# Overlap of the first chunk's output projection, modulation-row spreads and last recurrence block with the end of chunk 0's attention

A Trainium2 kernel in raw Bass, reviewed for correctness before it was run.

## The reference

~~~python
import jax, jax.numpy as jnp
from jax import lax
import numpy as np
D_MODEL = 1024
BATCH = 1
SEQ = 1024
DEPTH = 1
CTX_LEN = 256
GRID_W = 64
D_MIX = D_MODEL
HEAD_DIM = 64
D_ATTN = D_MIX // 2
N_Q_HEADS = D_ATTN // HEAD_DIM
N_KV_HEADS = 2
Q_PER_KV = N_Q_HEADS // N_KV_HEADS
D_KV = N_KV_HEADS * HEAD_DIM
D_LRU = D_MIX - D_ATTN
LRU_BLOCKS = 8
LRU_BLOCK = D_LRU // LRU_BLOCKS
CONV_W = 4
CONV_PAD_LEFT = 2
RG_C = 8.0
ROPE_THETA = 10000.0
ROPE_FREQS = HEAD_DIM // 4
Q_BLOCK = 128
D_IN = D_ATTN + 2 * D_KV + 2 * D_LRU
PEER_HEADS = 8
PEER_NKEYS = 128
PEER_N = PEER_NKEYS * PEER_NKEYS
PEER_DKEY = 256
PEER_TOPK = 16
PEER_CHUNK = 128
N_MOD = 6
EPS = 1e-6
kernel_name = "hybrid_rglru_gqa_peer_prefix_dit"
def rmsnorm(x, g):
    x32 = x.astype(jnp.float32)
    y = x32 * lax.rsqrt(jnp.mean(x32 * x32, axis=-1, keepdims=True) + EPS)
    return (y * g.astype(jnp.float32)).astype(x.dtype)
def modulate(h, shift, scale):
    return h * (1.0 + scale) + shift
def split_heads(t, n):
    return t.reshape(t.shape[:-1] + (n, HEAD_DIM))
def group_q(q):
    return q.reshape(q.shape[:2] + (N_KV_HEADS, Q_PER_KV, HEAD_DIM))
def axial_rope(x, row, col):
    inv = ROPE_THETA ** (-jnp.arange(ROPE_FREQS, dtype=jnp.float32) / ROPE_FREQS)
    ang = jnp.stack([row.astype(jnp.float32)[:, None] * inv,
                     col.astype(jnp.float32)[:, None] * inv], axis=1)
    cos = jnp.cos(ang)[None, :, None].astype(x.dtype)
    sin = jnp.sin(ang)[None, :, None].astype(x.dtype)
    xp = x.reshape(x.shape[:-1] + (2, 2, ROPE_FREQS))
    x1, x2 = xp[..., 0, :], xp[..., 1, :]
    out = jnp.stack([x1 * cos - x2 * sin, x1 * sin + x2 * cos], axis=-2)
    return out.reshape(x.shape)
def attend(q, k, v):
    s = jnp.einsum('bqkgd,bskd->bkgqs', q, k).astype(jnp.float32) * (HEAD_DIM ** -0.5)
    p = jax.nn.softmax(s, axis=-1).astype(v.dtype)
    return jnp.einsum('bkgqs,bskd->bqkgd', p, v)
def latent_attention(q, k_all, v_all):
    B, T = q.shape[:2]
    nb = T // Q_BLOCK
    qb = jnp.moveaxis(q.reshape(B, nb, Q_BLOCK, N_KV_HEADS, Q_PER_KV, HEAD_DIM), 1, 0)
    ob = lax.map(lambda qq: attend(qq, k_all, v_all), qb)
    return jnp.moveaxis(ob, 0, 1).reshape(B, T, D_ATTN)
def dwconv(x, w, b):
    T = x.shape[1]
    xp = jnp.pad(x, ((0, 0), (CONV_PAD_LEFT, CONV_W - 1 - CONV_PAD_LEFT), (0, 0)))
    return sum(xp[:, j:j + T] * w[j] for j in range(CONV_W)) + b
def rglru_coeffs(x, wa, ba, wi, bi, lam):
    xb = x.reshape(x.shape[:2] + (LRU_BLOCKS, LRU_BLOCK))
    r = jax.nn.sigmoid(jnp.einsum('btni,nij->btnj', xb, wa).reshape(x.shape) + ba)
    i = jax.nn.sigmoid(jnp.einsum('btni,nij->btnj', xb, wi).reshape(x.shape) + bi)
    log_a = -RG_C * r.astype(jnp.float32) * jax.nn.softplus(-lam.astype(jnp.float32))
    a = jnp.exp(log_a)
    b = jnp.sqrt(jnp.maximum(-jnp.expm1(2.0 * log_a), 0.0)) * (i * x).astype(jnp.float32)
    return a, b
def linear_scan(a, b, reverse):
    def combine(l, r):
        return l[0] * r[0], r[0] * l[1] + r[1]
    return lax.associative_scan(combine, (a, b), axis=1, reverse=reverse)[1]
def rglru_bidir(xc, xl, wa, ba, wi, bi, lam):
    yc, yl = 0.0, 0.0
    for d, reverse in ((0, False), (1, True)):
        ac, bc = rglru_coeffs(xc, wa[d], ba[d], wi[d], bi[d], lam[d])
        hc = linear_scan(ac, bc, reverse)
        h0 = hc[:, 0] if reverse else hc[:, -1]
        al, bl = rglru_coeffs(xl, wa[d], ba[d], wi[d], bi[d], lam[d])
        edge = -1 if reverse else 0
        bl = bl.at[:, edge].add(al[:, edge] * h0)
        hl = linear_scan(al, bl, reverse)
        yc = yc + hc
        yl = yl + hl
    return yc.astype(xc.dtype), yl.astype(xl.dtype)
def peer(h, wq, subkeys, u, v):
    shp = h.shape
    chunks = h.reshape(-1, PEER_CHUNK, D_MODEL)
    def one(xc):
        q = (xc @ wq).reshape(PEER_CHUNK, PEER_HEADS, 2, PEER_DKEY // 2)
        s = jnp.einsum('nhpd,hpkd->nhpk', q, subkeys).astype(jnp.float32)
        s1, i1 = lax.top_k(s[:, :, 0], PEER_TOPK)
        s2, i2 = lax.top_k(s[:, :, 1], PEER_TOPK)
        cand_s = (s1[..., :, None] + s2[..., None, :]).reshape(PEER_CHUNK, PEER_HEADS, PEER_TOPK * PEER_TOPK)
        cand_i = (i1[..., :, None] * PEER_NKEYS + i2[..., None, :]).reshape(PEER_CHUNK, PEER_HEADS, PEER_TOPK * PEER_TOPK)
        top_s, pos = lax.top_k(cand_s, PEER_TOPK)
        idx = jnp.take_along_axis(cand_i, pos, axis=-1)
        g = jax.nn.softmax(top_s, axis=-1).astype(xc.dtype)
        act = jax.nn.gelu(jnp.einsum('nhkd,nd->nhk', u[idx], xc))
        return jnp.einsum('nhk,nhkd->nd', g * act, v[idx])
    return lax.map(one, chunks).reshape(shp)
def setup_inputs(seed: int = 0) -> dict:
    key = jax.random.key(seed)
    ks = jax.random.split(key, 26)
    f32 = jnp.float32
    def nrm(k, shape, scale):
        return jax.random.normal(k, shape, f32) * scale
    def gain(k, n):
        return 1.0 + 0.02 * jax.random.normal(k, (DEPTH, n), f32)
    a0 = jax.random.uniform(ks[25], (DEPTH, 2, D_LRU), f32, 0.9, 0.999)
    rg_lambda = jnp.log(a0) - jnp.log1p(-a0)
    return {
        "x": nrm(ks[0], (BATCH, SEQ, D_MODEL), 1.0),
        "c": nrm(ks[1], (BATCH, D_MODEL), 1.0),
        "ctx": nrm(ks[2], (BATCH, CTX_LEN, D_MODEL), 1.0),
        "c_ctx": nrm(ks[3], (D_MODEL,), 1.0),
        "w_mod": nrm(ks[4], (DEPTH, D_MODEL, N_MOD * D_MODEL), 0.5 * D_MODEL ** -0.5),
        "b_mod": nrm(ks[5], (DEPTH, N_MOD * D_MODEL), 0.01),
        "g_pre_mix": gain(ks[6], D_MODEL),
        "g_post_mix": gain(ks[7], D_MODEL),
        "g_pre_ffn": gain(ks[8], D_MODEL),
        "g_post_ffn": gain(ks[9], D_MODEL),
        "w_in": nrm(ks[10], (DEPTH, D_MODEL, D_IN), D_MODEL ** -0.5),
        "q_norm_g": gain(ks[11], HEAD_DIM),
        "k_norm_g": gain(ks[12], HEAD_DIM),
        "conv_w": nrm(ks[13], (DEPTH, CONV_W, D_LRU), CONV_W ** -0.5),
        "conv_b": nrm(ks[14], (DEPTH, D_LRU), 0.01),
        "rg_wa": nrm(ks[15], (DEPTH, 2, LRU_BLOCKS, LRU_BLOCK, LRU_BLOCK), LRU_BLOCK ** -0.5),
        "rg_ba": nrm(ks[16], (DEPTH, 2, D_LRU), 0.01),
        "rg_wi": nrm(ks[17], (DEPTH, 2, LRU_BLOCKS, LRU_BLOCK, LRU_BLOCK), LRU_BLOCK ** -0.5),
        "rg_bi": nrm(ks[18], (DEPTH, 2, D_LRU), 0.01),
        "rg_lambda": rg_lambda,
        "w_out": nrm(ks[19], (DEPTH, D_MIX, D_MODEL), D_MIX ** -0.5),
        "peer_wq": nrm(ks[20], (DEPTH, D_MODEL, PEER_HEADS * PEER_DKEY), D_MODEL ** -0.5),
        "peer_subkeys": nrm(ks[21], (DEPTH, PEER_HEADS, 2, PEER_NKEYS, PEER_DKEY // 2), (PEER_DKEY // 2) ** -0.5),
        "peer_u": nrm(ks[22], (DEPTH, PEER_N, D_MODEL), D_MODEL ** -0.5),
        "peer_v": nrm(ks[23], (DEPTH, PEER_N, D_MODEL), D_MODEL ** -0.5),
    }
def reference(x, c, ctx, c_ctx, w_mod, b_mod, g_pre_mix, g_post_mix, g_pre_ffn, g_post_ffn,
              w_in, q_norm_g, k_norm_g, conv_w, conv_b, rg_wa, rg_ba, rg_wi, rg_bi, rg_lambda,
              w_out, peer_wq, peer_subkeys, peer_u, peer_v):
    B, T, _ = x.shape
    C = ctx.shape[1]
    ROWS = T // GRID_W
    row = jnp.repeat(jnp.arange(ROWS, dtype=jnp.int32), GRID_W)
    col = jnp.tile(jnp.arange(GRID_W, dtype=jnp.int32), ROWS)
    silu_c = jax.nn.silu(c)
    silu_cc = jax.nn.silu(c_ctx)
    cuts = [D_ATTN, D_ATTN + D_KV, D_ATTN + 2 * D_KV, D_ATTN + 2 * D_KV + D_LRU]
    for l in range(DEPTH):
        last = l == DEPTH - 1
        mod_x = (silu_c @ w_mod[l] + b_mod[l]).reshape(B, N_MOD, 1, D_MODEL)
        mod_c = (silu_cc @ w_mod[l] + b_mod[l]).reshape(N_MOD, 1, D_MODEL)
        sh1, sc1, g1, sh2, sc2, g2 = (mod_x[:, i] for i in range(N_MOD))
        csh1, csc1, cg1, csh2, csc2, cg2 = (mod_c[i] for i in range(N_MOD))
        px = modulate(rmsnorm(x, g_pre_mix[l]), sh1, sc1) @ w_in[l]
        pc = modulate(rmsnorm(ctx, g_pre_mix[l]), csh1, csc1) @ w_in[l]
        qx, kx, vx, lx, zx = jnp.split(px, cuts, axis=-1)
        qc, kc, vc, lc, zc = jnp.split(pc, cuts, axis=-1)
        qx = axial_rope(rmsnorm(split_heads(qx, N_Q_HEADS), q_norm_g[l]), row, col)
        kx = axial_rope(rmsnorm(split_heads(kx, N_KV_HEADS), k_norm_g[l]), row, col)
        kc = rmsnorm(split_heads(kc, N_KV_HEADS), k_norm_g[l])
        vc = split_heads(vc, N_KV_HEADS)
        k_all = jnp.concatenate([kc, kx], axis=1)
        v_all = jnp.concatenate([vc, split_heads(vx, N_KV_HEADS)], axis=1)
        attn_x = latent_attention(group_q(qx), k_all, v_all)
        yc, yl = rglru_bidir(dwconv(lc, conv_w[l], conv_b[l]), dwconv(lx, conv_w[l], conv_b[l]),
                             rg_wa[l], rg_ba[l], rg_wi[l], rg_bi[l], rg_lambda[l])
        lru_x = yl * jax.nn.gelu(zx)
        mix_x = jnp.concatenate([attn_x, lru_x], axis=-1) @ w_out[l]
        x_mid = x + g1 * rmsnorm(mix_x, g_post_mix[l])
        if not last:
            qc = rmsnorm(split_heads(qc, N_Q_HEADS), q_norm_g[l])
            attn_c = attend(group_q(qc), kc, vc).reshape(B, C, D_ATTN)
            lru_c = yc * jax.nn.gelu(zc)
            mix_c = jnp.concatenate([attn_c, lru_c], axis=-1) @ w_out[l]
            ctx = ctx + cg1 * rmsnorm(mix_c, g_post_mix[l])
            hc2 = modulate(rmsnorm(ctx, g_pre_ffn[l]), csh2, csc2)
            ctx = ctx + cg2 * rmsnorm(peer(hc2, peer_wq[l], peer_subkeys[l], peer_u[l], peer_v[l]), g_post_ffn[l])
        hx2 = modulate(rmsnorm(x_mid, g_pre_ffn[l]), sh2, sc2)
        ffn_x = peer(hx2, peer_wq[l], peer_subkeys[l], peer_u[l], peer_v[l])
        x = x_mid + g2 * rmsnorm(ffn_x, g_post_ffn[l])
    return x
_drawn_inputs = setup_inputs
def setup_inputs(seed=0):
    import zlib
    import numpy as np
    out = dict(_drawn_inputs(seed))
    spreads = {}
    factors = {'g_post_ffn': 8.0, 'q_norm_g': 8.0, 'k_norm_g': 8.0, 'rg_ba': 8.0, 'rg_bi': 6.926}
    for name, (base, spread) in spreads.items():
        noise = np.random.default_rng([zlib.crc32(name.encode()), seed]).standard_normal(out[name].shape)
        drawn = base * np.exp(spread * noise) if base else spread * noise
        out[name] = __import__('jax').numpy.asarray(drawn.astype(out[name].dtype))
    for name, factor in factors.items():
        out[name] = (out[name] * factor).astype(out[name].dtype)
    return out
~~~

## The kernel before

This version passed the check below.

Parts that the change does not touch are left out, as marked.

~~~python
from contextlib import ExitStack
import numpy as np
import concourse.bass as bass
from concourse import mybir
ALU = mybir.AluOpType
ACT = mybir.ActivationFunctionType
AX = mybir.AxisListType.X
F32 = mybir.dt.float32
U32 = mybir.dt.uint32
P = 128
D = 1024
KT = D // P
SEQ, CTX = 1024, 256
GRID_W = 64
NX, NC_ = SEQ // P, CTX // P
NTOK = NX + NC_
HD = 64
NQ, NKV = 8, 2
D_ATTN = NQ * HD
D_KV = NKV * HD
D_LRU = 512
LF = D_LRU // P
D_IN = D_ATTN + 2 * D_KV + 2 * D_LRU
QKV = D_ATTN + 2 * D_KV
CONV_W, PADL = 4, 2
GAP = 3
XLW = PADL + CTX + GAP + SEQ + 1
LW = CTX + GAP + SEQ
RG_C = 8.0
KEYS = CTX + SEQ
PH, NK, DK = 8, 128, 128
TOPK = 16
WIDE, NARROW = 4, 4
FULL = WIDE * TOPK
PAIRS = FULL + (TOPK - WIDE) * NARROW
SLOTS = PH * TOPK
HALF_SLOTS = SLOTS // 2
RING = 8
QUADS, QP = 4, 32
SELS = 8
EPS = 1e-6
NEG = -3.0e38
GELU_C, GELU_K = 0.044715, 0.7978845608028654
ATT_T = 3 * NQ
STRIDE = 2 * SLOTS
LEAD, TAIL = 60, 4
RUN = 4
MIXED = 3 * (SLOTS - TAIL - LEAD)
IDX_CUT = 32
G2_AT, TURN = 30, 56
HEAD_EVERY, FIRST_T = 4, 3
OUT_AT, ROWS_AT, HXT_AT, Q_AT = 35, 43, 46, 48
QT_AT, S_AT = (56, 61), (58, 63)
COLS_AHEAD = 8
IN_LOOP = (2, 5, 8, 8)
IN_FIRST = (11, 11, 11, 7)
MIX_AT, XM_AT = 83, 88
# ... lines 58 to 71 left out
def layer(nc, t):
    with ExitStack() as ctx:
        def sb(name, shape, dt=F32):
            return ctx.enter_context(nc.sbuf_tensor(name, shape, dt))
        def sem(name):
            return ctx.enter_context(nc.semaphore(name))
        ident = sb("ident", [P, P])
        wbig = sb("wbig", [P, KT * 2048])
        KVL, ZQ = KT * (2 * D_KV + D_LRU), KT * 512
# ... lines 81 to 88 left out
        rows = sb("rows", [P, D])
        G1, A2, B2, G2 = (32 * i for i in range(4))
        one_a2 = sb("one_a2", [P, 1])
        modc = sb("modc", [P, 4, KT])
        gcol = sb("gcol", [P, KT])
# ... lines 94 to 101 left out
        ARENA = 28752
# ... lines 103 to 113 left out
        XL = view(LF * XLW, LF, XLW)
        Z = view(LF * SEQ, LF, SEQ)
# ... lines 116 to 159 left out
        ATT_AT = ARENA - 4096
# ... lines 161 to 165 left out
        qc = view(4 * P, 4, P)
        lc = view(4 * P, 4, P)
        att = view(4 * P, 4, P)
        at[0] = 0
        wo = view(KT * D, KT, D)
        ring = view(RING * D, RING, D)
        xm_new, xm_next, xm_cur, hx_new = (view(D) for _ in range(4))
        mix = pr[:, 0:D]
        sq = pT.rearrange("p t n -> p (t n)")[:, 0:D]
# ... lines 175 to 197 left out
        psum = ctx.enter_context(nc.psum_tensor("psum", [P, 8 * 512], F32))
# ... lines 199 to 224 left out
        q_scr = nc.dram_tensor("q_scr", (NX, P, 4 * P), F32, kind="Internal").ap()
        l_scr = nc.dram_tensor("l_scr", (LF, P, SEQ), F32, kind="Internal").ap()
        S = {n: sem(n) for n in (
            "consts_made", "vec_chain", "act_chain", "pool_chain", "c_loaded", "bmod_loaded", "gcol_loaded",
            "gains_loaded", "wm_loaded0", "wm_loaded1", "wm_loaded2", "wm_loaded3", "wm_used", "sub_loaded",
            "rows_ready", "acc_zeroed", "acc_loaded", "staged_in0", "staged_in1", "mod_summed", "mod_rows", "mod_out",
            "silu_ready", "tanh_c", "g1_ready", "a2_ready", "b2_ready", "g2_ready",
            "modT_ready", "row_out", "modc_ready", "kvl_loaded", "w_q_loaded", "w_z_loaded", "x_loaded", "x_sq",
            "x_var", "x_sd", "xn_ready", "xT_first", "xT_ready", "hT_vec", "hT_act", "qkv_ready", "lru_ready",
            "z_ready", "lz_out", "qk_sq", "qk_var", "qk_sd", "rot_ready", "qkT_ready", "q_staged",
            "ff_free", "s_used", "k_staged", "q_stored", "tab_loaded", "lruw_loaded", "bd_zeroed", "bd_loaded",
            "xl_padded", "conv_done", "gates_r", "gates_i", "r_out", "i_out", "lru_a", "lru_m", "lru_i", "lru_s",
            "lru_free", "lru_out", "lc_first", "lru_stored0", "lru_stored1", "z_sq", "z_tanh", "z_in", "z_done", "lam_abs", "lam_exp",
            "lruk_ready", "wq_loaded", "wq_last", "wo_loaded",
            "q_loaded", "l_loaded", "xc_loaded", "scores_ready", "negmax_ready", "probs_ready", "probs_normed",
            "pt_ready", "pt_out", "pv_ready", "att_ready", "out_half", "mix_sq", "mix_var", "mix_sd",
            "xm_ready", "xm_sq", "xm_var", "xm_sd", "hx_ready", "hxT_ready", "hxT_out", "q_ready",
            "q_out", "qT_ready", "qT_out", "qT_first", "qT_moved", "s_first", "s_ready",  "gate_in", "gate_exp",
            "top_passed", "idx_ready", "xm_moved", "idx_taken", "idxT_ready", "idxT_copied", "idxT_taken", "hot_made", "u_opened",
# ... lines 244 to 253 left out
        def _(sp):
# ... lines 255 to 282 left out
            sp.wait_ge(S["rows_ready"], 1)
            for g, name in ((G1, "g_post_mix"), (A2, "g_pre_ffn"), (G2, "g_post_ffn")):
                sp.dma_start(rows[g:g + 1, :], t[name]).then_inc(S["gains_loaded"], 16)
            sp.wait_ge(S["bd_zeroed"], 1)
# ... lines 287 to 308 left out
            def store_l(f):
                sp.wait_ge(S["lru_out"], f + 1)
                sp.dma_start(l_scr[f], hf(f)[:, CTX + GAP:LW]).then_inc(S["lru_stored%d" % (f % 2)], 16)
            wqv = t["wq"].rearrange("(t p) n -> p t n", p=P)
# ... lines 313 to 321 left out
            sp.wait_ge(S["lru_i"], 2 * LF)
            sp.dma_start(wo, t["w_out"].rearrange("(t p) n -> p t n", p=P)).then_inc(S["wo_loaded"], 16)
            store_l(LF - 1)
            def load_front(n):
                sp.wait_ge(S["scores_ready"], NQ * n)
                sp.dma_start(qc, q_scr[bass.ds(n, 1)].rearrange("o p (j c) -> (o p) j c", j=4))\
                    .then_inc(S["q_loaded"], 16)
                sp.wait_ge(S["out_half"], 2 * n)
                sp.dma_start(lc, l_scr[:, :, bass.ds(n * P, P)].rearrange("f p c -> p f c"))\
                    .then_inc(S["l_loaded"], 16)
            def load_x(n):
                wait(sp, "xm_moved", n)
                sp.dma_start(xm_new, t["xin"][bass.ds(n + NC_, 1)].rearrange("o p d -> (o p) d"))\
                    .then_inc(S["xc_loaded"], 16)
            def store(c):
# ... lines 337 to 358 left out
        def _(pool):
# ... lines 360 to 368 left out
            nc.gpsimd.memset(bd, 0.0).then_inc(S["bd_zeroed"], 1)
            ch.link(nc.gpsimd.memset(one_a2[:, :], 0.0))
            ch.link(nc.gpsimd.memset(one_a2[A2:A2 + 1, :], 1.0))
            nc.gpsimd.memset(rows[:, :], 1.0).then_inc(S["rows_ready"], 1)
            pool.wait_ge(S["wm_used"], 1)
# ... lines 374 to 468 left out
        def _(act):
            ch = Chain(act, S["act_chain"])
            A = nc.scalar.activation
            act.wait_ge(S["c_loaded"], 32)
            A(csil, ccol, ACT.Tanh, scale=0.5).then_inc(S["tanh_c"], 1)
            def x_norm(m):
# ... lines 475 to 477 left out
                act.wait_ge(S["x_var"], m + 1)
                A(small[:, 2:4], small[:, 2:4], ACT.Sqrt).then_inc(S["x_sd"], 1)
            def x_mod(m, latent):
                sc_, sh_ = (0, 1) if latent else (2, 3)
# ... lines 482 to 486 left out
            def pair(m, latent, more):
                lo = 0 if latent else D_ATTN
                for tt in range(2):
# ... lines 490 to 493 left out
                    act.wait_ge(S["qk_var"], n + 1)
                    A(small[:, 16 + lo // HD:26], small[:, 16 + lo // HD:26], ACT.Sqrt).then_inc(S["qk_sd"], 1)
                    if tt and latent and more:
                        x_mod(m + 1, True)
# ... lines 498 to 547 left out
            def gate_i(k):
                d = k % 2
                act.wait_ge(S["gates_i"], k + 1)
                A(ti[d], psum[:, 0:LW], ACT.Tanh, scale=0.5, bias=lrub[:, d, 1, k // 2:k // 2 + 1])\
                    .then_inc(S["i_out"], 1)
            x_norm(0)
            act.wait_ge(S["modc_ready"], 1)
# ... lines 555 to 565 left out
            def lru_roots():
                ch.sync()
                for d in range(2):
                    A(bv[d], bv[d], ACT.Sqrt, scale=0.25).then_inc(S["lru_s"], 1)
            def probs(n, h):
                a, b = 44 + h % 2, 46 + h % 2
                act.wait_ge(S["negmax_ready"], n * NQ + h + 1)
                wait(act, "pt_ready", n * ATT_T + 3 * h)
                A(pr, psum[:, score_at(n):score_at(n) + KEYS], ACT.Exp, scale=HD ** -0.5, bias=small[:, a:a + 1],
                  accum_out=small[:, b:b + 1]).then_inc(S["probs_ready"], 1)
            def attention(n, early, cols):
                probs(n, 0)
                for h in range(NQ):
                    for g in range(3):
                        l, k = 3 * h + g, 4 if g < 2 else 2
                        cols(HEAD_EVERY * h + FIRST_T + g)
                        act.wait_ge(S["pt_ready"], n * ATT_T + l + 1)
                        A(pT[:, 4 * g:4 * g + k, :], bank(3 + l % 2 if early else 3)[:, 0:k * P], ACT.Copy)\
                            .then_inc(S["pt_out"], 1)
                    if h + 1 < NQ:
                        probs(n, h + 1)
                    cols(HEAD_EVERY * h + FIRST_T + 3)
                    act.wait_ge(S["pv_ready"], n * NQ + h + 1)
                    o = 64 * (h % 2)
                    pv = bank(5)[0:64, 128 * (h % 2):128 * (h % 2) + 128] if early else bank(3)[0:64, 0:P]
                    A(att[o:o + 64, h // 2, :], pv, ACT.Copy).then_inc(S["att_ready"], 1)
            def post(n, cols):
                cols(OUT_AT + 6)
                act.wait_ge(S["out_half"], 2 * n + 2)
                A(sq, psum[:, 0:D], ACT.Square, accum_out=small[:, 48:49]).then_inc(S["mix_sq"], 1)
                A(mix, psum[:, 0:D], ACT.Copy)
                act.wait_ge(S["mix_var"], n + 1)
                A(small[:, 49:50], small[:, 49:50], ACT.Sqrt).then_inc(S["mix_sd"], 1)
                cols(ROWS_AT)
                act.wait_ge(S["xm_ready"], n + 1)
                A(sq, xm_new, ACT.Square, accum_out=small[:, 48:49]).then_inc(S["xm_sq"], 1)
                act.wait_ge(S["xm_var"], n + 1)
                A(small[:, 49:50], small[:, 49:50], ACT.Sqrt).then_inc(S["xm_sd"], 1)
                cols(HXT_AT)
                act.wait_ge(S["hxT_ready"], n + 1)
                if n >= 3:
                    act.wait_ge(S["ff_free"], n - 1)
                A(hxT, bank(2, 2).rearrange("p (t n) -> p t n", t=KT), ACT.Copy).then_inc(S["hxT_out"], 1)
                def move_q(i):
                    cols(Q_AT + 3 * i + 3)
                    act.wait_ge(S["q_ready"], 4 * n + i + 1)
                    A(q_tok[:, 512 * (i % 2):512 * (i % 2) + 512], bank(i), ACT.Copy).then_inc(S["q_out"], 1)
                def move_qT(u):
                    cols(QT_AT[u])
                    act.wait_ge(S["qT_ready"], 2 * n + u - 1)
                    if u:
                        act.wait_ge(S["s_ready"], 2 * n + 1)
                    A(q_T, bank(2 * u, 2).rearrange("p (t n) -> p t n", t=8), ACT.Copy).then_inc(S["qT_out"], 1)
                if n == 0:
                    for i in range(4):
# ... lines 621 to 651 left out
            def root(c):
                act.wait_ge(S["ffn_var"], c + 1)
                A(small[:, 53:54], small[:, 53:54], ACT.Sqrt).then_inc(S["ffn_sd"], 1)
            def gelu(c):
                act.wait_ge(S["gelu_in"], c + 1)
# ... lines 657 to 672 left out
            def move_pv(h):
                o = 64 * (h % 2)
                act.wait_ge(S["pv_ready"], h + 1)
                A(att[o:o + 64, h // 2, :], first_pv(h), ACT.Copy).then_inc(S["att_ready"], 1)
            act.wait_ge(S["rot_ready"], NTOK)
            gate_r(1)
# ... lines 679 to 686 left out
                lru_clamp(f)
                if f:
                    move_pv(a - 1)
                lru_roots()
                gate_r(a + 2)
                for g in range(3):
                    move_pT(a, g)
                gate_a(a + 2)
                gate_i(a + 2)
                probs(0, a + 1)
                gate_r(a + 3)
                move_pv(a)
                gate_a(a + 3)
                for g in range(3):
                    move_pT(a + 1, g)
                gate_i(a + 3)
                probs(0, a + 2)
            lru_clamp(LF - 1)
            move_pv(NQ - 3)
            lru_roots()
            for h in (NQ - 2, NQ - 1):
                for g in range(3):
                    move_pT(h, g)
                if h + 1 < NQ:
                    probs(0, h + 1)
                move_pv(h)
            act.wait_ge(S["lru_out"], LF)
            post(0, none)
            gates(0)
            attention(1, True, none)
            post(1, none)
            act.wait_ge(S["hot_made"], 1)
            gelu(0)
            move_weights(0)
            columns(0, 0, LEAD)
            gates(1)
            for k in range(NX - 2):
                made = [LEAD]
                def cols(b):
                    hi = min(LEAD + b // RUN * RUN + COLS_AHEAD, SLOTS)
                    columns(k, made[0], hi)
                    made[0] = max(made[0], hi)
                cols(0)
                attention(k + 2, False, cols)
                post(k + 2, cols)
                cols(SLOTS)
                lead(k + 1, 2 * k + 6)
                gates(k + 2)
            columns(NX - 2, LEAD, SLOTS)
            lead(NX - 1, 2 * NX)
            columns(NX - 1, LEAD, SLOTS)
            move_sum(NX - 1)
            square_sum(NX - 1, 2 * NX)
            root(NX - 1)
        @block.vector
        def _(dve):
            ch = Chain(dve, S["vec_chain"])
            V = nc.vector
# ... lines 745 to 767 left out
            def pair(m, latent, more):
                h0 = 0 if latent else NQ
                lo = h0 * HD
                for tt in range(2):
# ... lines 772 to 787 left out
                    wait(dve, "qkT_ready", n)
                    parts = [(1, NQ, 10)] + ([(0, 0, NQ)] if latent else [])
                    for i, a, b in parts:
                        k_ = b - a
# ... lines 792 to 833 left out
                    if tt == 0 and not more:
                        dve.wait_ge(S["mod_rows"], 1)
                        dve.wait_ge(S["gains_loaded"], 48)
                        V.scalar_tensor_tensor(rows[:, :], bank(2, 2), one_a2[:, 0:1], rows[:, :],
                                               ALU.add, ALU.mult).then_inc(S["mod_out"], 1)
                if latent:
# ... lines 840 to 849 left out
            def lru_in(k):
                f, d = k // 2, k % 2
                dve.wait_ge(S["lru_a"], k + 1)
                V.scalar_tensor_tensor(bv[d], bv[d], 1.0, tr[d], ALU.add, ALU.mult).then_inc(S["lru_m"], 1)
                dve.wait_ge(S["i_out"], k + 1)
                V.scalar_tensor_tensor(ti[d], ti[d], 1.0, cu(f), ALU.add, ALU.mult).then_inc(S["lru_i"], 1)
            def conv(f):
# ... lines 857 to 909 left out
            lx = slice(CTX + GAP, LW)
            def lru_scan(s):
                f, d = s // 2, s % 2
                a_, b_ = av[d], bv[d]
# ... lines 914 to 932 left out
            def join(f):
                y, g = hf(f)[:, lx], Z[:, f, :]
                if f == LF - 1:
                    ch.link(V.tensor_tensor(lc[:, f, :], y[:, 0:P], hb[:, CTX + GAP:CTX + GAP + P], ALU.add))
                    ch.link(V.scalar_tensor_tensor(lc[:, f, :], lc[:, f, :], 0.5, g[:, 0:P], ALU.mult, ALU.mult))
                    dve.sem_inc(S["lc_first"], 1)
                ch.link(V.tensor_tensor(y, y, hb[:, lx], ALU.add))
                if f < LF - 1:
                    ch.link(V.scalar_tensor_tensor(lc[:, f, :], y[:, 0:P], 0.5, g[:, 0:P], ALU.mult, ALU.mult))
                    dve.sem_inc(S["lc_first"], 1)
                ch.link(V.scalar_tensor_tensor(y, y, 0.5, g, ALU.mult, ALU.mult))
                dve.sem_inc(S["lru_out"], 1)
            def negmax(n, h):
                a = 44 + h % 2
                dve.wait_ge(S["scores_ready"], n * NQ + h + 1)
                ch.link(V.tensor_reduce(small[:, a:a + 1], psum[:, score_at(n):score_at(n) + KEYS], AX, ALU.max))
                V.tensor_scalar(small[:, a:a + 1], small[:, a:a + 1], -HD ** -0.5, None, ALU.mult)\
                    .then_inc(S["negmax_ready"], 1)
            def normalise(n, h):
                b = 46 + h % 2
                dve.wait_ge(S["probs_ready"], n * NQ + h + 1)
                ch.link(V.reciprocal(small[:, b:b + 1], small[:, b:b + 1]))
                V.tensor_scalar(pr, pr, small[:, b:b + 1], None, ALU.mult).then_inc(S["probs_normed"], 1)
            def attention(n, fill, at):
                first_max, first_norm, next_max, every = at
                fill(first_max)
                negmax(n, 0)
                for h in range(NQ):
                    fill(first_norm + every * h)
                    normalise(n, h)
                    if h + 1 < NQ:
                        fill(next_max + every * h)
                        negmax(n, h + 1)
            def variance(count, at_, sq, var):
                dve.wait_ge(S[sq], count)
# ... lines 968 to 1031 left out
                                               selv[:, 0].rearrange("p h k -> p (h k)"), float(NK),
                                               selv[:, 1].rearrange("p h k -> p (h k)"), ALU.mult, ALU.add))
                ch.link(V.tensor_copy(idx_new[:, 64 * u:64 * u + 64], idxf[:, 64 * u:64 * u + 64]))
                dve.sem_inc(S["idx_ready"], 1)
            def route(n, between):
                retrieve(n, 0, between)
                retrieve(n, 1, lambda: None)
                t3 = top.rearrange("p (h k) -> p h k", k=TOPK)
                g3 = gate.rearrange("p (h k) -> p h k", k=TOPK)
                V.tensor_tensor(g3, t3, t3[:, :, 0:1].broadcast_to([P, PH, TOPK]), ALU.subtract)\
                    .then_inc(S["gate_in"], 1)
            def post(n, fill):
                fill(MIX_AT)
                variance(n + 1, 48, "mix_sq", "mix_var")
                fill(MIX_AT + 2)
                rstd(n + 1, 48, "mix_sd")
                dve.wait_ge(S["g1_ready"], n + 1)
                ch.link(V.scalar_tensor_tensor(mix, mix, small[:, 50:51], bank(2, 2), ALU.mult, ALU.mult))
                dve.wait_ge(S["xc_loaded"], 16 * n + 16)
                ch.link(V.tensor_tensor(xm_new, xm_new, mix, ALU.add))
                dve.sem_inc(S["xm_ready"], 1)
                fill(XM_AT)
                variance(n + 1, 48, "xm_sq", "xm_var")
                fill(XM_AT + 2)
                rstd(n + 1, 48, "xm_sd")
                dve.wait_ge(S["a2_ready"], n + 1)
                ch.link(V.scalar_tensor_tensor(hx_new, xm_new, small[:, 50:51], bank(2, 2), ALU.mult, ALU.mult))
                dve.wait_ge(S["b2_ready"], n + 1)
                ch.link(V.tensor_tensor(hx_new, hx_new, bank(0, 2), ALU.add))
                dve.sem_inc(S["hx_ready"], 1)
            def gates(n):
                g3 = gate.rearrange("p (h k) -> p h k", k=TOPK)
                dve.wait_ge(S["gate_exp"], n + 1)
                ch.link(V.tensor_reduce(small[:, 56:64], g3, AX, ALU.add))
                ch.link(V.reciprocal(small[:, 56:64], small[:, 56:64]))
                ch.link(V.tensor_tensor(g3, g3, small[:, 56:64].unsqueeze(2).broadcast_to([P, PH, TOPK]), ALU.mult))
            def u_slots(c, lo, hi):
                for j in range(lo, hi):
                    r = landed(dve, c, u_place(c, j))
                    V.tensor_tensor_reduce(ring[:, r, :], ring[:, r, :], hx_cur, 1.0, 0.0, ALU.mult, ALU.add,
                                           act_[:, j:j + 1]).then_inc(S["u_used"], 1)
            def weights(c):
                dve.wait_ge(S["u_used"], c * SLOTS + SLOTS)
                ch.link(V.tensor_tensor(gx, act_, act_, ALU.mult))
                ch.link(V.tensor_scalar(gx, gx, GELU_C, 1.0, ALU.mult, ALU.add))
                V.tensor_tensor(gx, gx, act_, ALU.mult).then_inc(S["gelu_in"], 1)
                ch.link(V.scalar_tensor_tensor(wt, act_, 0.5, gate, ALU.mult, ALU.mult))
                dve.wait_ge(S["gelu_tanh"], c + 1)
                ch.link(V.scalar_tensor_tensor(wt, gx, 1.0, wt, ALU.add, ALU.mult))
                dve.sem_inc(S["w_ready"], 1)
            def finish(c):
                rstd(c + 1, 52, "ffn_sd")
                dve.wait_ge(S["g2_ready"], c + 1)
                ch.link(V.scalar_tensor_tensor(ff, ff, small[:, 54:55], bank(0, 2), ALU.mult, ALU.mult))
                ch.link(V.tensor_tensor(ff, ff, xm_cur, ALU.add))
                dve.sem_inc(S["out_ready"], 1)
            def turn_indices(n):
                dve.wait_ge(S["idxT_ready"], n + 1)
                wait(dve, "idxT_taken", n)
                V.tensor_copy(idx_t[:, :], idxT_ps).then_inc(S["idxT_copied"], 1)
            def copy(dst, src):
                ch.link(V.tensor_copy(dst, src))
            def filler(c):
                done = [0]
                def fill(upto):
                    hi = min(upto, SLOTS)
                    u_slots(c, done[0], hi)
                    done[0] = max(done[0], hi)
                return fill
            def none(j):
                pass
            negmax(0, 0)
            lru_in(1)
            for f in range(LF):
                a = 2 * f
                normalise(0, a)
                if f == 0:
                    z_gelu(NX // 2)
                if f + 2 < LF:
                    conv(f + 2)
                lru_scan(a)
                negmax(0, a + 1)
                lru_scan(a + 1)
                if f + 1 < LF:
                    lru_in(a + 2)
                normalise(0, a + 1)
                join(f)
                if f + 1 < LF:
                    negmax(0, a + 2)
                    lru_in(a + 3)
            post(0, none)
            copy(hx_cur, hx_new)
            copy(xm_cur, xm_new)
            dve.sem_inc(S["xm_moved"], 1)
            route(0, lambda: None)
            turn_indices(0)
            gates(0)
            fill = filler(0)
            attention(1, fill, IN_FIRST)
            post(1, fill)
            fill(SLOTS)
            weights(0)
            copy(hx_cur, hx_new)
            copy(xm_next, xm_new)
            dve.sem_inc(S["xm_moved"], 1)
            route(1, lambda: None)
            turn_indices(1)
            for k in range(NX - 2):
                fill = filler(k + 1)
                fill(2)
                gates(k + 1)
                attention(k + 2, fill, IN_LOOP)
                post(k + 2, fill)
                fill(SLOTS)
                weights(k + 1)
                copy(hx_cur, hx_new)
                route(k + 2, lambda: variance(k + 1, 52, "ffn_sq", "ffn_var"))
                finish(k)
                copy(xm_cur, xm_next)
                copy(xm_next, xm_new)
                dve.sem_inc(S["xm_moved"], 1)
                turn_indices(k + 2)
# ... lines 1154 to 1161 left out
        def _(pe):
            M = nc.tensor.matmul
            T = nc.tensor.transpose
# ... lines 1165 to 1172 left out
            def gate(k, g):
# ... lines 1174 to 1178 left out
                else:
                    wait(pe, "i_out", k)
                for o in range(0, LW, 512):
                    w = min(512, LW - o)
# ... lines 1183 to 1185 left out
            def mod_sum():
                pe.wait_ge(S["mod_summed"], 1)
                for i in range(2):
                    for g, b in ((G1, 0), (B2, 2), (A2, 4), (G2, 6)):
                        ins = M(bank(2 + i)[g:g + QP, :], lhsT=ones[:, 0:QP], rhs=acc[:, b + i, :],
                                start=True, stop=True)
# ... lines 1192 to 1261 left out
            pe.wait_ge(S["kvl_loaded"], 16)
            pe.wait_ge(S["modc_ready"], 1)
            pair(0, False, True)
            pe.wait_ge(S["w_q_loaded"], 16)
            pe.wait_ge(S["w_z_loaded"], 16)
            for m in range(1, NTOK // 2):
                pair(m, True, m + 1 < NTOK // 2)
            def turn_probs(h, g):
                l = 3 * h + g
                if g == 0:
                    pe.wait_ge(S["probs_normed"], h + 1)
                    if h == 0:
                        pe.wait_ge(S["mod_out"], 1)
                else:
                    wait(pe, "att_ready", h)
                wait(pe, "pt_out", l - 1)
                for j in range(4 if g < 2 else 2):
                    kt = 4 * g + j
                    ins = T(bank(6 + l % 2)[:, j * P:(j + 1) * P], pr[:, kt * P:(kt + 1) * P], ident[:, :])
                ins.then_inc(S["pt_ready"], 1)
            def values(h):
                pe.wait_ge(S["pt_out"], 3 * h + 3)
                for kt in range(NTOK):
                    ins = M(first_pv(h), lhsT=v[:, kt, 64 * (h // 4):64 * (h // 4) + 64], rhs=pT[:, kt, :],
                            start=(kt == 0), stop=(kt == NTOK - 1))
                ins.then_inc(S["pv_ready"], 1)
            def scores(n, h):
                if h == 0:
                    pe.wait_ge(S["q_loaded"], 16 * n + 16)
                    wait(pe, "idxT_copied", n)
                wait(pe, "probs_ready", n * NQ + h)
                o, at_ = 64 * (h % 2), score_at(n)
                for b in range(0, KEYS, 512):
                    w = min(512, KEYS - b)
                    ins = M(psum[:, at_ + b:at_ + b + w], lhsT=qc[o:o + 64, h // 2, :], rhs=kT[o:o + 64, h // 4, b:b + w],
                            start=True, stop=True)
                ins.then_inc(S["scores_ready"], 1)
            def attention(n, early, fill):
                scores(n, 0)
                for h in range(NQ):
                    fill(HEAD_EVERY * h + FIRST_T)
                    if h + 1 < NQ:
                        scores(n, h + 1)
                    pe.wait_ge(S["probs_normed"], n * NQ + h + 1)
                    if not early:
                        pe.wait_ge(S["att_ready"], n * NQ + h)
                    for g in range(3):
                        fill(HEAD_EVERY * h + FIRST_T + g)
                        l = 3 * h + g
                        wait(pe, "pt_out", n * ATT_T + l - (1 if early else 0))
                        for j in range(4 if g < 2 else 2):
                            kt = 4 * g + j
                            ins = T(bank(3 + l % 2 if early else 3)[:, j * P:(j + 1) * P],
                                    pr[:, kt * P:(kt + 1) * P], ident[:, :])
                        ins.then_inc(S["pt_ready"], 1)
                    fill(HEAD_EVERY * h + FIRST_T + 3)
                    if early:
                        wait(pe, "att_ready", n * NQ + h - 1)
                    pv = bank(5)[0:64, 128 * (h % 2):128 * (h % 2) + 128] if early else bank(3)[0:64, 0:P]
                    for kt in range(NTOK):
                        if kt == 8 or early and kt % 4 == 0:
                            pe.wait_ge(S["pt_out"], n * ATT_T + 3 * h + kt // 4 + 1)
                        elif kt == 0:
                            pe.wait_ge(S["pt_out"], n * ATT_T + 3 * h + 3)
                        ins = M(pv, lhsT=v[:, kt, 64 * (h // 4):64 * (h // 4) + 64], rhs=pT[:, kt, :],
                                start=(kt == 0), stop=(kt == NTOK - 1))
                    ins.then_inc(S["pv_ready"], 1)
            def spread(b, r, ready):
                for i in range(2):
                    ins = M(bank(b + i), lhsT=ident[r:r + 1, r:r + 1].broadcast_to([1, P]),
                            rhs=rows[r:r + 1, 512 * i:512 * i + 512], start=True, stop=True)
                ins.then_inc(S[ready], 1)
            def post(n, fill):
                fill(OUT_AT)
                pe.wait_ge(S["att_ready"], n * NQ + NQ)
                pe.wait_ge(S["wo_loaded"], 16)
                def out(i, kt):
                    return M(bank(i), lhsT=att[:, kt, :] if kt < 4 else lc[:, kt - 4, :],
                             rhs=wo[:, kt, 512 * i:512 * i + 512], start=(kt == 0), stop=(kt == KT - 1))
                if n == 0:
                    pe.wait_ge(S["i_out"], 2 * LF)
                    for kt in range(KT):
                        if kt >= 4:
                            pe.wait_ge(S["lc_first"], kt - 3)
                        for i in range(2):
                            ins = out(i, kt)
                            if kt == KT - 1:
                                ins.then_inc(S["out_half"], 1)
                else:
                    pe.wait_ge(S["l_loaded"], 16 * n)
                    for i in range(2):
                        for kt in range(KT):
                            fill(OUT_AT + 3 * i + kt // 3)
                            ins = out(i, kt)
                        ins.then_inc(S["out_half"], 1)
                spread(2, G1, "g1_ready")
                fill(ROWS_AT)
                pe.wait_ge(S["xm_ready"], n + 1)
                spread(2, A2, "a2_ready")
                spread(0, B2, "b2_ready")
                fill(HXT_AT)
                pe.wait_ge(S["hx_ready"], n + 1)
                for kt in range(KT):
                    ins = T(psum[:, 1024 + kt * P:1024 + (kt + 1) * P], hx_new[:, kt * P:(kt + 1) * P], ident[:, :])
                ins.then_inc(S["hxT_ready"], 1)
                fill(Q_AT)
                pe.wait_ge(S["hxT_out"], n + 1)
                pe.wait_ge(S["wq_loaded"], 16)
                pe.wait_ge(S["wq_last"], 16)
                pe.wait_ge(S["sub_loaded"], 16)
                def q(i):
                    for kt in range(KT):
                        fill(Q_AT + 3 * i + kt // 3)
                        ins = M(bank(i), lhsT=hxT[:, kt, :], rhs=wq[:, kt, 512 * i:512 * i + 512],
                                start=(kt == 0), stop=(kt == KT - 1))
                    ins.then_inc(S["q_ready"], 1)
                def turn_q(u):
                    fill(QT_AT[u])
                    pe.wait_ge(S["q_out"], 4 * n + 2 * u + 2)
                    for j in range(8):
                        ins = T(bank(2 * u + j // 4)[:, (j % 4) * P:(j % 4 + 1) * P], q_tok[:, j * P:(j + 1) * P],
                                ident[:, :])
                    ins.then_inc(S["qT_ready"], 1)
                def compare(u):
                    fill(S_AT[u])
                    pe.wait_ge(S["qT_out"], 2 * n + u - 1)
# ... lines 1388 to 1423 left out
                T(idxT_ps, idxf, ident[:, :]).then_inc(S["idxT_ready"], 1)
            def v_slots(c, lo, hi):
                for j in range(lo, hi):
                    q, i = j % QUADS, j // QUADS
                    pe.wait_ge(S["sel_ready"], c * SLOTS + j + 1)
                    r = landed(pe, c, v_place(c, j))
                    for b in range(2):
                        ins = M(bank(4 + b)[QP * q:QP * q + QP, :], lhsT=sel[:, j % SELS, :],
                                rhs=ring[:, r, 512 * b:512 * b + 512], start=(i == 0), stop=(i == QP - 1))
                    ins.then_inc(S["v_used"], 1)
            def none(b):
                pass
            gate(1, 0)
            pe.wait_ge(S["k_staged"], NTOK)
            pe.wait_ge(S["q_staged"], NX)
            scores(0, 0)
            gate(1, 1)
            pe.wait_ge(S["lz_out"], LF + 2 * LF * (NTOK // 2 - 1))
            gate(2, 0)
            for s in range(2 * LF):
                if s + 1 < 2 * LF:
                    scores(0, s + 1)
                for g in range(3):
                    turn_probs(s, g)
                if s + 2 < 2 * LF:
                    gate(s + 2, 1)
                values(s)
                if s + 3 < 2 * LF:
                    gate(s + 3, 0)
            post(0, none)
            turn_indices(0)
            attention(1, True, none)
            post(1, none)
            turn_weights(0)
            v_slots(0, 0, TURN)
            turn_indices(1)
            v_slots(0, TURN, LEAD)
            for k in range(NX - 2):
                done = [LEAD]
                def fill(b):
                    hi = min(LEAD + b // RUN * RUN, SLOTS)
                    v_slots(k, done[0], hi)
                    done[0] = max(done[0], hi)
                attention(k + 2, False, fill)
                post(k + 2, fill)
                fill(SLOTS)
                turn_weights(k + 1)
                v_slots(k + 1, 0, G2_AT)
                pe.wait_ge(S["s_used"], 2 * k + 5)
                spread(0, G2, "g2_ready")
                v_slots(k + 1, G2_AT, TURN)
                turn_indices(k + 2)
                v_slots(k + 1, TURN, LEAD)
            v_slots(NX - 2, LEAD, SLOTS)
            turn_weights(NX - 1)
            v_slots(NX - 1, 0, G2_AT)
            spread(0, G2, "g2_ready")
            v_slots(NX - 1, G2_AT, SLOTS - RING)
            pe.wait_ge(S["out_ready"], NX - 1)
            spread(0, G2, "g2_ready")
            v_slots(NX - 1, SLOTS - RING, SLOTS)
def _rope_tables():
# ... lines 1486 to 1496 left out
def kernel(**inputs):
# ... lines 1498 to 1519 left out
    t = {n: nc.dram_tensor("in_" + n, a.shape, F32, kind="ExternalInput").ap() for n, a in arrays.items()}
    t["out"] = nc.dram_tensor("out", (NX, P, D), F32, kind="ExternalOutput").ap()
# ... lines 1522 to 1526 left out
~~~

## The change

The change shortens the serial stretch after chunk 0's attention. Most of the first output projection is issued between the last two heads. The A2 and B2 rows go to PSUM banks that are idle by then, so they no longer wait for `xm_ready`. Vector interleaves the last two recurrence scans with the last two softmax steps, and Scalar touches `Sqrt` early so the table switch is off the critical path.

~~~diff
--- before.py
+++ after.py
@@ -590,8 +590,10 @@
                     pv = bank(5)[0:64, 128 * (h % 2):128 * (h % 2) + 128] if early else bank(3)[0:64, 0:P]
                     A(att[o:o + 64, h // 2, :], pv, ACT.Copy).then_inc(S["att_ready"], 1)
             def post(n, cols):
                 cols(OUT_AT + 6)
+                if n == 0:
+                    A(small[:, 48:49], one_a2[:, 0:1], ACT.Sqrt)
                 act.wait_ge(S["out_half"], 2 * n + 2)
                 A(sq, psum[:, 0:D], ACT.Square, accum_out=small[:, 48:49]).then_inc(S["mix_sq"], 1)
                 A(mix, psum[:, 0:D], ACT.Copy)
                 act.wait_ge(S["mix_var"], n + 1)
@@ -709,9 +711,8 @@
                     move_pT(h, g)
                 if h + 1 < NQ:
                     probs(0, h + 1)
                 move_pv(h)
-            act.wait_ge(S["lru_out"], LF)
             post(0, none)
             gates(0)
             attention(1, True, none)
             post(1, none)
@@ -1054,11 +1055,12 @@
                 variance(n + 1, 48, "xm_sq", "xm_var")
                 fill(XM_AT + 2)
                 rstd(n + 1, 48, "xm_sd")
                 dve.wait_ge(S["a2_ready"], n + 1)
-                ch.link(V.scalar_tensor_tensor(hx_new, xm_new, small[:, 50:51], bank(2, 2), ALU.mult, ALU.mult))
+                ch.link(V.scalar_tensor_tensor(hx_new, xm_new, small[:, 50:51], bank(4 if n == 0 else 2, 2),
+                                               ALU.mult, ALU.mult))
                 dve.wait_ge(S["b2_ready"], n + 1)
-                ch.link(V.tensor_tensor(hx_new, hx_new, bank(0, 2), ALU.add))
+                ch.link(V.tensor_tensor(hx_new, hx_new, bank(6 if n == 0 else 0, 2), ALU.add))
                 dve.sem_inc(S["hx_ready"], 1)
             def gates(n):
                 g3 = gate.rearrange("p (h k) -> p h k", k=TOPK)
                 dve.wait_ge(S["gate_exp"], n + 1)
@@ -1108,14 +1110,19 @@
                 if f == 0:
                     z_gelu(NX // 2)
                 if f + 2 < LF:
                     conv(f + 2)
-                lru_scan(a)
-                negmax(0, a + 1)
-                lru_scan(a + 1)
                 if f + 1 < LF:
+                    lru_scan(a)
+                    negmax(0, a + 1)
+                    lru_scan(a + 1)
                     lru_in(a + 2)
-                normalise(0, a + 1)
+                    normalise(0, a + 1)
+                else:
+                    negmax(0, a + 1)
+                    lru_scan(a)
+                    normalise(0, a + 1)
+                    lru_scan(a + 1)
                 join(f)
                 if f + 1 < LF:
                     negmax(0, a + 2)
                     lru_in(a + 3)
@@ -1284,8 +1291,21 @@
                 for kt in range(NTOK):
                     ins = M(first_pv(h), lhsT=v[:, kt, 64 * (h // 4):64 * (h // 4) + 64], rhs=pT[:, kt, :],
                             start=(kt == 0), stop=(kt == NTOK - 1))
                 ins.then_inc(S["pv_ready"], 1)
+            def out_first(kt):
+                if kt == 0:
+                    pe.wait_ge(S["wo_loaded"], 16)
+                    pe.wait_ge(S["i_out"], 2 * LF)
+                if kt < 4:
+                    pe.wait_ge(S["att_ready"], 2 * kt + 2)
+                else:
+                    pe.wait_ge(S["lc_first"], kt - 3)
+                for i in range(2):
+                    ins = M(bank(i), lhsT=att[:, kt, :] if kt < 4 else lc[:, kt - 4, :],
+                            rhs=wo[:, kt, 512 * i:512 * i + 512], start=(kt == 0), stop=(kt == KT - 1))
+                    if kt == KT - 1:
+                        ins.then_inc(S["out_half"], 1)
             def scores(n, h):
                 if h == 0:
                     pe.wait_ge(S["q_loaded"], 16 * n + 16)
                     wait(pe, "idxT_copied", n)
@@ -1338,16 +1358,10 @@
                 def out(i, kt):
                     return M(bank(i), lhsT=att[:, kt, :] if kt < 4 else lc[:, kt - 4, :],
                              rhs=wo[:, kt, 512 * i:512 * i + 512], start=(kt == 0), stop=(kt == KT - 1))
                 if n == 0:
-                    pe.wait_ge(S["i_out"], 2 * LF)
-                    for kt in range(KT):
-                        if kt >= 4:
-                            pe.wait_ge(S["lc_first"], kt - 3)
-                        for i in range(2):
-                            ins = out(i, kt)
-                            if kt == KT - 1:
-                                ins.then_inc(S["out_half"], 1)
+                    out_first(3)
+                    out_first(7)
                 else:
                     pe.wait_ge(S["l_loaded"], 16 * n)
                     for i in range(2):
                         for kt in range(KT):
@@ -1355,11 +1369,12 @@
                             ins = out(i, kt)
                         ins.then_inc(S["out_half"], 1)
                 spread(2, G1, "g1_ready")
                 fill(ROWS_AT)
-                pe.wait_ge(S["xm_ready"], n + 1)
-                spread(2, A2, "a2_ready")
-                spread(0, B2, "b2_ready")
+                if n:
+                    pe.wait_ge(S["xm_ready"], n + 1)
+                spread(2 if n else 4, A2, "a2_ready")
+                spread(0 if n else 6, B2, "b2_ready")
                 fill(HXT_AT)
                 pe.wait_ge(S["hx_ready"], n + 1)
                 for kt in range(KT):
                     ins = T(psum[:, 1024 + kt * P:1024 + (kt + 1) * P], hx_new[:, kt * P:(kt + 1) * P], ident[:, :])
@@ -1446,9 +1461,14 @@
                 for g in range(3):
                     turn_probs(s, g)
                 if s + 2 < 2 * LF:
                     gate(s + 2, 1)
+                if s == NQ - 1:
+                    out_first(6)
                 values(s)
+                if s == NQ - 2:
+                    for kt in (0, 1, 2, 4, 5):
+                        out_first(kt)
                 if s + 3 < 2 * LF:
                     gate(s + 3, 0)
             post(0, none)
             turn_indices(0)
~~~

## The check

The check is the build for the chip, then a run in the instruction-level simulator with its race detector on. The run must end, and the outputs must be finite and agree with the reference within bounds. The ways it can end:

A. it passes
B. a data race: two accesses to the same memory (SBUF, PSUM or DRAM) that nothing orders, a PSUM bank conflict among them
C. a semaphore race: a wait that different increments can meet, or an increment or clear that is not ordered with a wait and can change what the wait sees
D. deadlock or hang: instructions wait on each other for ever, whether the build finds the cycle, the simulator stops, or the run times out
E. NaN or inf turns up in an output or on the way
F. wrong values: finite, but they differ from the reference by more than the check allows
G. a read of memory that was never written or still holds another tile's data, or an access out of bounds
H. the build refuses the kernel: no space, an operand or instruction that the hardware rules do not allow, or a check of the builder such as low-precision accumulation
I. the chip stops the program with an error

## The review, before the run

**Banks 0 and 1 (early projection).** The gate matmuls own `psum[:, 0:LW]`, which is banks 0 to 2. Gates are issued for `s + 2 < 8` and `s + 3 < 8`, so the last is `gate(7, 1)` at s = 5. `out_first(0)` comes at s = 6 after `pe.wait_ge(S["i_out"], 2 * LF)`, so Scalar has finished its last gate read. Chunk 0's scores must avoid the live gate banks and banks 6 and 7. That leaves banks 3 to 5 (inferred, since `score_at` is not shown).

The issue order is 0, 1, 2, 4, 5, 6, 3, 7. Every kt appears once, `start` falls on the first and `stop` on the last. Matmuls interleaved with the group go to other banks, so they cannot clear its written-bits.

**Operands.** `att[:, kt]` holds heads 2kt and 2kt+1, and the wait is `att_ready >= 2 * kt + 2`. `lc[:, kt - 4]` waits for `lc_first >= kt - 3`; `join` increments that after a linked write. Concurrent writes touch other slices.

`out_half` is incremented twice, only at kt = 7. This matches Scalar's wait of 2 and the sync engine's wait before reloading `lc`.

**Deadlock.** Tensor now blocks on `wo_loaded` before head 7's transposes.
- The `wo` load needs `lru_i` = 8, which comes from `lru_in(7)` at the end of Vector's f = 2. That needs only gates from s ≤ 5.
- `att_ready >= 6` needs `move_pv(5)`, which follows `values(5)`.
- Vector's new order is normalise 6, negmax 7, scan 6, normalise 7, scan 7, join. `negmax(0, 7)` needs `scores(0, 7)`, issued at the start of s = 6.
- Scan 6 should need Scalar's last `lru_roots()`, which precedes head 6's copies. `probs(0, 7)` waits for head 6's transposes, already issued before `out_first`.

No cycle is visible.

**Banks 4 to 7 (A2, B2).** Head 7's scores are consumed before `probs_normed` reaches 8. The transposes in banks 6 and 7 are drained before `values(7)`, which waits for `pt_out` = 24. The g > 0 `att_ready` wait in `turn_probs` suggests that `first_pv` also lives there. `out_first(3)` waits for `att_ready` = 8, so that read is finished too.

Vector reads `bank(4, 2)` and `bank(6, 2)` after `a2_ready` and `b2_ready`. Tensor waits for `hx_ready` before any later write. G1 stays in banks 2 and 3, so dropping `xm_ready` for n = 0 overwrites nothing.

**Removed `lru_out` wait.** Before Scalar next waits for Vector (`mix_var`), it writes only `small[:, 48:49]`, `sq` (on `pT`) and `mix` (on `pr`). `pr` and `pT` were already live beside the recurrence buffers, so `join(3)` does not use them. Their Tensor readers finished by `pt_ready` = 24 and `pv_ready` = 8. Vector issues `mix_var` after `join(3)`, which orders everything later.

**Warm-up `Sqrt`.** `one_a2` is fully initialised with 0 and 1, so no NaN arises. Its Pool writes reach Scalar through `rows_ready`, `gains_loaded` and Vector's later increments.

Column 48 is then overwritten by the `Square` accumulator with no semaphore between the two Scalar writes. The kernel already relies on in-order Scalar completion: `A(mix, ...)` has no increment of its own and is covered by `mix_sd`. A strict detector might still object to this write after write.

**Scan 7 directly before `join(3)`.** Previously `normalise`, with its linked reciprocal, stood between them. `join` reads `hb` at once. If the hidden tail of `lru_scan` is not linked, this is a same-engine read after write. Vector results that are read next on Vector are linked everywhere visible, so a linked tail is likely.

**Numerics.** Only the fp32 summation order of chunk 0's projection changes. Shapes and dtypes match the old calls, and the Vector operations still have one PSUM input each.

**Least trust:** the same-engine pairs, meaning the two writes of `small[:, 48:49]` and scan 7 into `join(3)`.

A 70%, B 19%, C 2%, D 4%, E 1%, F 2%, G 1%, H 1%, I 0%.

Forecast: A

## The result

The version failed with a data race.

~~~text
RaceCondition: Single-core race (core 0)
WRITE(small) without proper synchronization with prior op WRITE(small) which is Activation instruction #226, but this WRITE is only synchronized with Activation instructions through #225.
Prior Instruction I-9304 : ACT Activation out=[dt.float32@small_set+48:[[64, 128], [1, 1]]] in=[dt.float32@one_a2_set:[[1, 128], [1, 1]], 0, 1, 0] func=ActivationFunctionType.Sqrt 
Current Instruction I-9306 : ACT Activation wait:S[out_half]>=2 out=[dt.float32@arena_set+25936:[[28752, 128], [1, 1024]], dt.float32@small_set+48:[[64, 128], [1, 1]]] in=[dt.float32@psum_set:[[4096, 128], [1, 1024]], 0, 1, 0] func=ActivationFunctionType.Square  update:S[mix_sq]++1
~~~

## The repair

A later version passed the same check. Against the failing version:

~~~diff
--- before.py
+++ after.py
@@ -586,19 +586,19 @@
                         probs(n, h + 1)
                     cols(HEAD_EVERY * h + FIRST_T + 3)
                     act.wait_ge(S["pv_ready"], n * NQ + h + 1)
                     o = 64 * (h % 2)
                     pv = bank(5)[0:64, 128 * (h % 2):128 * (h % 2) + 128] if early else bank(3)[0:64, 0:P]
                     A(att[o:o + 64, h // 2, :], pv, ACT.Copy).then_inc(S["att_ready"], 1)
             def post(n, cols):
                 cols(OUT_AT + 6)
                 if n == 0:
-                    A(small[:, 48:49], one_a2[:, 0:1], ACT.Sqrt)
+                    A(small[:, 43:44], one_a2[:, 0:1], ACT.Sqrt)
                 act.wait_ge(S["out_half"], 2 * n + 2)
                 A(sq, psum[:, 0:D], ACT.Square, accum_out=small[:, 48:49]).then_inc(S["mix_sq"], 1)
                 A(mix, psum[:, 0:D], ACT.Copy)
                 act.wait_ge(S["mix_var"], n + 1)
                 A(small[:, 49:50], small[:, 49:50], ACT.Sqrt).then_inc(S["mix_sd"], 1)
                 cols(ROWS_AT)
                 act.wait_ge(S["xm_ready"], n + 1)
                 A(sq, xm_new, ACT.Square, accum_out=small[:, 48:49]).then_inc(S["xm_sq"], 1)
                 act.wait_ge(S["xm_var"], n + 1)
~~~

## Why

**The fault.** The change adds one Scalar instruction to `post`, run when `n == 0`:

`A(small[:, 48:49], one_a2[:, 0:1], ACT.Sqrt)`

The next Scalar activation in that function is

`A(sq, psum[:, 0:D], ACT.Square, accum_out=small[:, 48:49]).then_inc(S["mix_sq"], 1)`

Both write column 48 of `small`. The `Sqrt` increments no semaphore. The only wait between the two is `act.wait_ge(S["out_half"], 2 * n + 2)`, and Tensor raises `out_half`. Nothing Scalar waits for there can depend on the completion of the `Sqrt`.

**How the message comes about.**
1. With `n = 0` the wait is `out_half >= 2`, as the message prints it: `wait:S[out_half]>=2`.
2. Tensor raises `out_half` twice in `out_first(7)`, which `post(0, none)` issues after `out_first(3)`.
3. `out_first(3)` waits for `att_ready >= 2 * 3 + 2 = 8`. The eighth increment comes from `move_pv(h)` at `h = NQ - 1`.
4. That `move_pv` is the last Scalar activation before `post(0, none)`, since it ends the loop over the last two heads and `cols` is `none`. The `Sqrt` follows it directly.

So the wait proves that Scalar has finished everything up to `move_pv(7)`, and stops one instruction short of the `Sqrt`. This fits the message: the earlier write is Activation instruction #226, and the later one is "only synchronized with Activation instructions through #225". Reading #225 as `move_pv(7)` is an inference from code order. The two operand lists, `small_set+48` with input `one_a2_set` and `small_set+48` as the second output of the `Square`, identify the pair beyond doubt.

**The repair.** It is one line. The `Sqrt` now writes `small[:, 43:44]`. The two instructions no longer share bytes, so no order between them is needed. This removes the conflict and does not merely hide it. The result of the `Sqrt` is not meant to be used: in the failing version the `Square` overwrote it. The function and the input `one_a2[:, 0:1]` are unchanged, so the early use of `Sqrt` stays.

No line shown uses column 43 for anything else. The left-out lines cannot be searched, but the repaired version passed.

Giving the `Sqrt` an increment and making Scalar wait for it before the `Square` should also order the pair (not run). It would add a wait that the spare column avoids.

**What has nothing to do with it.** The repair leaves all other parts of the change alone, and that version passed:
- `out_first` and its new place between the last heads,
- the moves of A2 and B2 to banks 4 to 7,
- the skipped `xm_ready` wait for `n = 0`,
- the new order of `lru_scan`, `normalise` and `negmax`,
- the removal of `act.wait_ge(S["lru_out"], LF)`. That wait stood before `post(0, none)`, and thus before the `Sqrt`, so it could not have ordered the pair either.

**Not settled.** No timing is shown, so whether the early `Sqrt` saves a table switch on the critical path is open.

## On a chip

Harm on a chip is unlikely, though no run shows it. The Trainium skill's TensorE page gives ScalarE a strictly in-order queue, and the `Square` must stream 1024 elements before its sum is complete, while the `Sqrt` writes one element per partition. No page measures two unfenced ScalarE writes to one address; if the `Sqrt` did land last, the sum of squares would become 0 or 1 and chunk 0's norm would be wrong.

## The review in hindsight

The review found the exact pair, listed it under "Least trust", and still forecast A with B at 19%.

The step that went wrong is: "The kernel already relies on in-order Scalar completion: `A(mix, ...)` has no increment of its own and is covered by `mix_sd`." That precedent is a different case. Vector uses `mix` only after `mix_sd`, an increment by a later Scalar instruction, so a semaphore raised after the copy stands between writer and user. After the new `Sqrt`, no Scalar increment comes before the `Square`. Program order alone was taken to be as good as a completed later instruction.

The code pointed the other way before any run. Scalar has its own `Chain(act, S["act_chain"])` and calls `ch.sync()` before the in-place roots in `lru_roots`. The visible reuses of columns 48 and 49 in `post` each stand behind a Vector round trip: `mix_var`, `xm_ready`, `xm_var`. Following `out_half >= 2` back to `att_ready >= 8` and `move_pv(7)`, which the review had nearly all in hand, ends one instruction before the `Sqrt`.

The other doubt, scan 7 into `join(3)`, was unfounded: the repaired version passed with it unchanged. The bank, count and deadlock tracing also held.

## What to carry to other kernels

When an instruction is added only for its side effect, such as an early table load, give its output a location that nothing nearby writes or reads. For two overlapping writes on Scalar with no explicit drain or barrier between them, follow the waits before the second one back to the last instruction they prove finished on that engine; if the first write lies after that point, expect a race report as here, even though the two are in program order. Tensor's accumulating matmuls into one bank pass here without such a wait, so the test does not carry over to every engine as it stands. An unfenced write that passes because its user waits for a later increment of the same engine is no precedent for a pair with no such increment between.
